# A change to a kernel

A Trainium2 kernel in Tile. Each change is traced through the code before it is run; then its result is given, and at the end why.

## The inputs

From the reference program:

~~~python
D_MODEL = 1024
BATCH = 1
SEQ = 512
DEPTH = 2
HEAD_DIM = 64
SWA_HEADS = 6
SWA_KV_HEADS = 2
SWA_GROUP = SWA_HEADS // SWA_KV_HEADS
SWA_WINDOW = 128
DIL_WINDOWS = (128, 512, 2048)
DIL_RATES = (1, 4, 16)
DIL_GROUPS = 3
DIL_HEADS_PER_GROUP = 2
DIL_HEADS = DIL_GROUPS * DIL_HEADS_PER_GROUP
MEM_HEADS = 4
MEM_LEN = 256
N_BUCKETS = 32
MAX_DISTANCE = 2048
SELF_HEADS = SWA_HEADS + DIL_HEADS
FFN_DIM = 2816
BLOCK = 128
N_BRANCH = 3
N_SANDWICH = 6
EPS = 1e-6
A_Q = SWA_HEADS * HEAD_DIM
A_KV = SWA_KV_HEADS * HEAD_DIM
B_W = DIL_HEADS * HEAD_DIM
C_W = MEM_HEADS * HEAD_DIM
P_IN = A_Q + 2 * A_KV + 3 * B_W + C_W
kernel_name = "hybrid_swa_dilated_memory_macaron_block"
_drawn_inputs = setup_inputs
def setup_inputs(seed: int = 0) -> dict:
    key = jax.random.key(seed)
    ks = jax.random.split(key, 20)
    f32 = jnp.float32
    def nrm(k, shape, fan_in):
        return jax.random.normal(k, shape, f32) * (fan_in ** -0.5)
    return {
        "x": jax.random.normal(ks[0], (BATCH, SEQ, D_MODEL), f32),
        "mem": jax.random.normal(ks[1], (BATCH, MEM_LEN, D_MODEL), f32),
        "rel_bias": 0.5 * jax.random.normal(ks[2], (N_BUCKETS, SELF_HEADS), f32),
        "norm_gain": 1.0 + 0.05 * jax.random.normal(ks[3], (DEPTH, N_SANDWICH, D_MODEL), f32),
        "mem_norm_gain": 1.0 + 0.05 * jax.random.normal(ks[4], (DEPTH, D_MODEL), f32),
        "w_ffn1_in": nrm(ks[5], (DEPTH, D_MODEL, 2 * FFN_DIM), D_MODEL),
        "w_ffn1_out": nrm(ks[6], (DEPTH, FFN_DIM, D_MODEL), FFN_DIM),
        "w_in": nrm(ks[7], (DEPTH, D_MODEL, P_IN), D_MODEL),
        "sinks": 0.5 * jax.random.normal(ks[8], (DEPTH, SWA_HEADS), f32),
        "w_mem_kv": nrm(ks[9], (DEPTH, D_MODEL, 2 * C_W), D_MODEL),
        "w_gate": nrm(ks[10], (DEPTH, D_MODEL, N_BRANCH * D_MODEL), D_MODEL),
        "b_gate": 0.01 * jax.random.normal(ks[11], (DEPTH, N_BRANCH, D_MODEL), f32),
        "w_br_a": nrm(ks[12], (DEPTH, A_Q, D_MODEL), A_Q),
        "w_br_b": nrm(ks[13], (DEPTH, B_W, D_MODEL), B_W),
        "w_br_c": nrm(ks[14], (DEPTH, C_W, D_MODEL), C_W),
        "w_o": nrm(ks[15], (DEPTH, D_MODEL, D_MODEL), D_MODEL),
        "w_ffn2_in": nrm(ks[16], (DEPTH, D_MODEL, 2 * FFN_DIM), D_MODEL),
        "w_ffn2_out": nrm(ks[17], (DEPTH, FFN_DIM, D_MODEL), FFN_DIM),
    }
def setup_inputs(seed=0):
    import zlib
    import numpy as np
    out = dict(_drawn_inputs(seed))
    spreads = {}
    factors = {'sinks': 5.46, 'b_gate': 8.0}
    for name, (base, spread) in spreads.items():
        noise = np.random.default_rng([zlib.crc32(name.encode()), seed]).standard_normal(out[name].shape)
        drawn = base * np.exp(spread * noise) if base else spread * noise
        out[name] = __import__('jax').numpy.asarray(drawn.astype(out[name].dtype))
    for name, factor in factors.items():
        out[name] = (out[name] * factor).astype(out[name].dtype)
    return out
~~~

## The kernel

This version passes the check below. Parts that the changes do not touch are left out, as marked.

~~~python
from contextlib import ExitStack, contextmanager
import concourse.bass as bass
import concourse.tile as tile
from concourse import mybir
from concourse._compat import with_exitstack
F32 = mybir.dt.float32
F32R = mybir.dt.float32r
AF = mybir.ActivationFunctionType
ALU = mybir.AluOpType
PSUM = bass.MemoryType.PSUM
P = 128
S = 512
HF = 256
KD = 8
DEPTH = 2
EPS = 1e-6
N_BIG, N_RAW, N_WH, N_WL = 53, 4, 5, 5
AHEAD = 400
NEG = -1e30
CHUNKS = ((0, 8), (8, 8), (16, 6))
C_ID, C_J, C_Z1, C_Z2, C_M1, C_M2, C_N = 0, 128, 256, 388, 528, 532, 536
NA, NB1, NB2 = 383, 255, 63
O_A, O_B0, O_B1, O_B2 = 0, 383, 766, 1021
N_OH = 1084
@with_exitstack
def trunk(ctx, tc, xT, memT, rel, gains, mgains, sinks, bgate, w1i, w1o, wz, wkv, wg, wbr, wo, w2i, w2o,
          cst, oneh, out):
    nc = tc.nc
    def pool(name, bufs, space=None):
        kw = {"space": space} if space is not None else {}
        return ctx.enter_context(tc.tile_pool(name=name, bufs=bufs, **kw))
    const = pool("const", 1)
    xpool = pool("xpool", 1)
    big = pool("big", N_BIG)
    raw = pool("raw", N_RAW)
    whp = pool("whp", N_WH)
    wlp = pool("wlp", N_WL)
    scr = pool("scr", 16)
    sml = pool("sml", 4)
    mmp = pool("mmp", 4, PSUM)
    scp = pool("scp", 2, PSUM)
    ptp = pool("ptp", 1, PSUM)
    op = pool("op", 1, PSUM)
    dram = pool("dram", 1, bass.MemoryType.DRAM)
    def bank(pool_, name):
        return pool_.tile([P, 512], F32, tag="b", name=name)
    @contextmanager
    def prio(delta):
        at = tc.cur_priority
        tc.cur_priority = max(0, at + delta)
        yield
        tc.cur_priority = at
    cs = const.tile([P, C_N], F32, name="cs")
    nc.gpsimd.dma_start(cs, cst)
    ident = cs[:, C_ID:C_ID + P]
    ones = const.tile([P, 1], F32, name="ones")
    nc.vector.memset(ones, 1.0)
    mhalf = const.tile([P, 8], F32, name="mhalf")
    nc.vector.memset(mhalf, -0.5)
    gt = const.tile([P, DEPTH * 6 * KD], F32, name="gt")
    nc.gpsimd.dma_start(gt, gains)
    mg = const.tile([P, DEPTH * KD], F32, name="mg")
    nc.gpsimd.dma_start(mg, mgains)
    bg = const.tile([P, DEPTH * 24], F32, name="bg")
    nc.gpsimd.dma_start(bg, bgate)
    sk = const.tile([P, DEPTH * 6], F32, name="sk")
    nc.gpsimd.dma_start(sk, bass.AP(tensor=sinks.tensor, offset=sinks.offset, ap=[[0, P], [1, DEPTH * 6]]))
    X = []
    for f in range(KD):
        t = xpool.tile([P, S], F32, tag=f"x{f}", name=f"x{f}")
        nc.sync.dma_start(t[:, :HF], xT[f * P:(f + 1) * P, :HF])
        X.append(t)
    with prio(AHEAD):
        for f in range(KD):
            nc.gpsimd.dma_start(X[f][:, HF:], xT[f * P:(f + 1) * P, HF:])
    nc.vector.tensor_scalar(bg, bg, 0.5, None, op0=ALU.mult)
    for l in range(DEPTH):
        for n in (1, 5):
            c = (l * 6 + n) * KD
            nc.vector.tensor_scalar(gt[:, c:c + KD], gt[:, c:c + KD], 0.5, None, op0=ALU.mult)
    def gcol(l, n, f):
        c = (l * 6 + n) * KD + f
        return gt[:, c:c + 1]
    def load(units, inter=False):
        kt, n = units[0][0].shape[1:]
        step = 1024 // n
        spans = [(k0, min(step, kt - k0)) for k0 in range(0, kt, step)]
        res = [[] for _ in units]
        order = [(u, sp) for sp in spans for u in range(len(units))] if inter else \
            [(u, sp) for u in range(len(units)) for sp in spans]
        with prio(-AHEAD):
            for u, (k0, kk) in order:
                src, nm = units[u]
                c = kk * n
                r = raw.tile([P, 1024], F32, tag="raw", name=f"raw_{nm}_{k0}")
                h = whp.tile([P, 1024], F32R, tag="wh", name=f"wh_{nm}_{k0}")
                lo = wlp.tile([P, 1024], F32R, tag="wl", name=f"wl_{nm}_{k0}")
                nc.sync.dma_start(r[:, :c].rearrange("p (k n) -> p k n", n=n), src[:, k0:k0 + kk])
                nc.scalar.copy(h[:, :c], r[:, :c])
                nc.vector.tensor_tensor(lo[:, :c], r[:, :c], h[:, :c].bitcast(F32), op=ALU.subtract)
                for k in range(kk):
                    res[u].append((h[:, k * n:(k + 1) * n], lo[:, k * n:(k + 1) * n]))
        return res
    def split(src, nm, scale=None):
        h = big.tile([P, S], F32R, tag="b", name="h_" + nm)
        lo = big.tile([P, S], F32R, tag="b", name="l_" + nm)
        if scale is None:
            nc.scalar.copy(h, src)
            nc.vector.tensor_tensor(lo, src, h.bitcast(F32), op=ALU.subtract)
        else:
            nc.scalar.activation(h, src, AF.Copy, scale=scale)
            nc.vector.scalar_tensor_tensor(lo, src, scale, h.bitcast(F32), op0=ALU.mult, op1=ALU.subtract)
        return h, lo
    def mm3(dst, w, wc, x, tok, first, last):
        wh, wl = w
        xh, xl = x
        nc.tensor.matmul(dst, wh[:, wc], xh[:, tok], start=first, stop=False)
        nc.tensor.matmul(dst, wh[:, wc], xl[:, tok], start=False, stop=False)
        nc.tensor.matmul(dst, wl[:, wc], xh[:, tok], start=False, stop=last)
    ALL = slice(0, S)
    HALVES = (slice(0, HF), slice(HF, S))
    def cols(j):
        return slice(j * P, (j + 1) * P)
    def group(specs, xs, tok, kouter, nm):
        n = tok.stop - tok.start
        per = 512 // n
        res = []
        for i in range(len(specs)):
            if i % per == 0:
                b = bank(mmp, f"{nm}{i}")
            res.append(b[:, i % per * n:(i % per + 1) * n])
        K = len(xs)
        if kouter:
            order = [(k, i) for k in range(K) for i in range(len(specs))]
        else:
            order = [(k, i) for i in range(len(specs)) for k in range(K)]
        for k, i in order:
            w, j = specs[i]
            mm3(res[i], w[k], cols(j), xs[k], tok, k == 0 and (not kouter or i % per == 0),
                k == K - 1 and (not kouter or i % per == per - 1))
        return res
    def rstd_cols(accs, n, nm):
        c = n // P
        st = bank(ptp, "st_" + nm)
        for i in range(c):
            for j, a in enumerate(accs):
                nc.tensor.matmul(st[:, i:i + 1], a[:, i * P:(i + 1) * P], ones, start=j == 0,
                                 stop=j == len(accs) - 1)
        v = sml.tile([P, 4], F32, tag="var", name="var_" + nm)
        nc.vector.tensor_scalar(v[:, :c], st[:, :c], 1.0 / (KD * P), EPS, op0=ALU.mult, op1=ALU.add)
        r = sml.tile([P, 4], F32, tag="rstd", name="rstd_" + nm)
        nc.gpsimd.tensor_tensor(r[:, :c], v[:, :c], mhalf[:, :c], op=ALU.pow)
        return r
    def rows(colv, c, nm):
        b = bank(scp, "row_" + nm)
        for i in range(c):
            nc.tensor.matmul(b[:, i * P:(i + 1) * P], colv[:, i:i + 1].to_broadcast([P, P]), ident,
                             start=True, stop=True)
        return b
    def square(src, nm):
        q = scr.tile([P, HF], F32, tag="s", name="sq_" + nm)
        nc.scalar.activation(q, src, AF.Square)
        return q
    def sumsq(acc, src, nm):
        q = square(src, nm)
        if acc is not None:
            nc.gpsimd.tensor_tensor(q, acc, q, op=ALU.add)
        return q
    class Hs:
        pass
    def new_h(nm):
        h = Hs()
        h.t = [(big.tile([P, S], F32R, tag="b", name=f"hh{k}_{nm}"),
                big.tile([P, S], F32R, tag="b", name=f"hl{k}_{nm}")) for k in range(KD)]
        h.R = big.tile([P, S], F32, tag="b", name="R_" + nm)
        return h
    def pre_tile(h, f, tok, l, n):
        hh, hl = h.t[f]
        g = gcol(l, n, f)
        nc.scalar.activation(hh[:, tok], X[f][:, tok], AF.Copy, scale=g)
        nc.vector.scalar_tensor_tensor(hl[:, tok], X[f][:, tok], g, hh[:, tok].bitcast(F32),
                                       op0=ALU.mult, op1=ALU.subtract)
    def pre_stat(h, tok, nm):
        acc = None
        for f in range(KD):
            acc = sumsq(acc, X[f][:, tok], nm)
        b = rows(rstd_cols([acc], HF, nm), 2, nm)
        nc.scalar.copy(h.R[:, tok], b[:, :HF])
    def post_tile(Y, b, f, tok, l, n):
        t = scr.tile([P, HF], F32, tag="s", name="upd")
        nc.vector.scalar_tensor_tensor(t, Y[f][:, tok], gcol(l, n, f), b[:, :HF], op0=ALU.mult, op1=ALU.mult)
        nc.vector.tensor_tensor(X[f][:, tok], X[f][:, tok], t, op=ALU.add)
    def tail(Y, accs, specs, xs, l, n, nxt, nm, finish):
        h = new_h(nm) if nxt is not None else None
        stats = []
        for i, tok in enumerate(HALVES):
            got = group(specs, xs, tok, True, f"y{i}_{nm}")
            acc, rest = accs[i], []
            for j, p in enumerate(got):
                finish(4 + j, tok, p)
                if j < 2:
                    acc = sumsq(acc, Y[4 + j][:, tok], nm)
                else:
                    rest.append(square(Y[4 + j][:, tok], nm))
            stats.append([acc] + rest)
        for i, tok in enumerate(HALVES):
            b = rows(rstd_cols(stats[i], HF, f"p{i}{nm}"), 2, f"p{i}{nm}")
            for f in range(KD):
                post_tile(Y, b, f, tok, l, n)
                if nxt is not None:
                    pre_tile(h, f, tok, nxt[0], nxt[1])
                else:
                    nc.sync.dma_start(out[f * P:(f + 1) * P, tok], X[f][:, tok])
            if nxt is not None:
                pre_stat(h, tok, f"q{i}{nm}")
        return h
    def ffn(l, h, wi, wout, n_post, nxt, nm):
        Y = [None] * KD
        accs = None
        for ci, (c0, cn) in enumerate(CHUNKS):
            U = []
            for g in range(c0 // 2, (c0 + cn) // 2):
                first = g == 0
                wa, wb = load([(wi[l, g, 0], f"a{g}{nm}"), (wi[l, g, 1], f"b{g}{nm}")], first)
                xs = h.t
                specs = [(wa, 0), (wa, 1), (wb, 0), (wb, 1)]
                uu = [big.tile([P, S], F32, tag="b", name=f"u{g}{j}{nm}") for j in range(2)]
                for tok in (HALVES if first else (ALL,)):
                    n = tok.stop - tok.start
                    got = group(specs, xs, tok, first, f"ab{g}{nm}")
                    for j in range(2):
                        pa, pb = got[j], got[2 + j]
                        s = big.tile([P, S], F32, tag="b", name="s")
                        nc.vector.tensor_tensor(s[:, :n], pa, h.R[:, tok], op=ALU.mult)
                        nc.scalar.activation(s[:, :n], s[:, :n], AF.Silu)
                        nc.gpsimd.tensor_tensor(s[:, :n], s[:, :n], h.R[:, tok], op=ALU.mult)
                        nc.vector.tensor_tensor(uu[j][:, tok], pb, s[:, :n], op=ALU.mult)
                for j in range(2):
                    U.append(split(uu[j], f"u{g}{j}{nm}"))
            lastc = ci == len(CHUNKS) - 1
            def finish(f, tok, p, ci=ci):
                if ci == 0:
                    if Y[f] is None:
                        Y[f] = big.tile([P, S], F32, tag="b", name=f"y{f}{nm}")
                    nc.scalar.copy(Y[f][:, tok], p)
                else:
                    nc.vector.tensor_tensor(Y[f][:, tok], Y[f][:, tok], p, op=ALU.add)
            for fg in range(2):
                w = load([(wout[l, fg, :, c0:c0 + cn, :], f"o{ci}{fg}{nm}")])[0]
                specs = [(w, j) for j in range(4)]
                if lastc and fg == 1:
                    h = tail(Y, accs, specs, U, l, n_post, nxt, nm, finish)
                else:
                    got = group(specs, U, ALL, fg == 0, f"y{ci}{fg}{nm}")
                    for j, p in enumerate(got):
                        finish(4 * fg + j, ALL, p)
                    if lastc:
                        accs = [None, None]
                        for f in range(4):
                            for i, tok in enumerate(HALVES):
                                accs[i] = sumsq(accs[i], Y[f][:, tok], nm)
        return h
    h = new_h("s")
    for tok in HALVES:
        for f in range(KD):
            pre_tile(h, f, tok, 0, 0)
        pre_stat(h, tok, f"s{tok.start}")
    Rm = const.tile([P, HF], F32, name="Rm")
    rm = const.tile([P, 2], F32, name="rm")
    def mem_tile(f, nm):
        t = scr.tile([P, HF], F32, tag="s", name=f"mem{f}{nm}")
        nc.sync.dma_start(t, memT[f * P:(f + 1) * P, :])
        return t
    def mem_norm():
        acc = None
        for f in range(KD):
            acc = sumsq(acc, mem_tile(f, "n"), "m")
        r = rstd_cols([acc], HF, "m")
        nc.vector.tensor_copy(rm, r[:, :2])
        b = rows(r, 2, "m")
        nc.scalar.copy(Rm, b[:, :HF])
    def memory(l):
        hs = []
        for f in range(KD):
            m = mem_tile(f, f"l{l}")
            t = big.tile([P, 2, HF], F32R, tag="b", name=f"mh{f}{l}")
            g = mg[:, l * KD + f:l * KD + f + 1]
            nc.scalar.activation(t[:, 0], m, AF.Copy, scale=g)
            nc.vector.scalar_tensor_tensor(t[:, 1], m, g, t[:, 0].bitcast(F32), op0=ALU.mult, op1=ALU.subtract)
            hs.append((t[:, 0], t[:, 1]))
        kc = big.tile([P, 2, HF], F32, tag="b", name=f"kc{l}")
        vc = big.tile([P, 2, HF], F32, tag="b", name=f"vc{l}")
        w = load([(wkv[l, 0], f"kc{l}")])[0]
        got = group([(w, 0), (w, 1)], hs, slice(0, HF), False, f"kc{l}")
        for j in range(2):
            nc.vector.tensor_tensor(kc[:, j], got[j], Rm, op=ALU.mult)
        w = load([(wkv[l, 1], f"vc{l}")])[0]
        b = bank(mmp, f"vc{l}")
        for j in range(2):
            p = b[:, j * HF:(j + 1) * HF]
            for k in range(KD):
                mm3(p, hs[k], cols(j), w[k], slice(0, HF), k == 0, k == KD - 1)
            nc.scalar.activation(vc[:, j], p, AF.Copy, scale=rm[:, j:j + 1])
        return kc, vc
    bt = dram.tile([5, P, S], F32, name="bt")
    def tables():
        tb = scr.tile([33, 12], F32, tag="tb", name="tb", bufs=1)
        nc.vector.memset(tb, 1.0)
        nc.gpsimd.dma_start(tb[:32], rel)
        vec = dram.tile([12, 384], F32, name="vec")
        for i, (o, n, h0, nh) in enumerate(((O_A, NA, 0, 6), (O_B0, NA, 6, 2), (O_B1, NB1, 8, 2),
                                            (O_B2, NB2, 10, 2))):
            oh = big.tile([P, S], F32, tag="b", name=f"oh{i}")
            nc.gpsimd.dma_start(oh[:33, :n], oneh[:, o:o + n])
            p = bank(scp, f"vec{i}")
            nc.tensor.matmul(p[:nh, :n], tb[:, h0:h0 + nh], oh[:33, :n], start=True, stop=True)
            v = big.tile([P, S], F32, tag="b", name=f"vec{i}")
            nc.vector.tensor_copy(v[:nh, :n], p[:nh, :n])
            nc.gpsimd.dma_start(vec[h0:h0 + nh, :n], v[:nh, :n])
        for hd in range(12):
            w = 256 if hd < 8 else P
            bf = big.tile([P, S], F32, tag="b", name=f"bf{hd}")
            if hd < 10:
                src = bass.AP(tensor=vec.tensor, offset=vec.offset + hd * 384, ap=[[1, P], [1, w]])
                nc.gpsimd.dma_start(bf[:, :w], src)
            else:
                nc.vector.memset(bf[:, :w], NEG)
                src = bass.AP(tensor=vec.tensor, offset=vec.offset + hd * 384, ap=[[1, 32], [1, 32]])
                for q in range(4):
                    nc.gpsimd.dma_start(bf[32 * q:32 * q + 32, 32 * (3 - q):32 * (4 - q)], src)
            p = bank(scp, f"b{hd}")
            nc.tensor.matmul(p[:, :w], cs[:, C_J:C_J + P], bf[:, :w], start=True, stop=True)
            t = scr.tile([P, 256], F32, tag="s", name=f"bias{hd}")
            nc.scalar.copy(t[:, :w], p[:, :w])
            pair, at = (hd % 3, hd // 3 * 256) if hd < 6 else (3, (hd - 6) * 256) if hd < 8 else (4, (hd - 8) * P)
            nc.gpsimd.dma_start(bt[pair, :, at:at + w], t[:, :w])
    def mix(l, h, nm):
        Z = {}
        KC, VC = memory(l)
        BT = []
        for i in range(5):
            t = big.tile([P, S], F32, tag="b", name=f"bias{i}{nm}")
            nc.sync.dma_start(t, bt[i])
            BT.append(t)
        def z_out(names, got, tok):
            n = tok.stop - tok.start
            for nme, p in zip(names, got):
                kind = nme[0]
                rate = {"qb1": 4, "kb1": 4, "vb1": 4, "qb2": 16, "kb2": 16, "vb2": 16}.get(nme, 1)
                if nme not in Z:
                    Z[nme] = big.tile([P, S], F32, tag="b", name=f"{nme}{nm}")
# ... lines 352 to 360 left out
        def z_group(units, halves):
            names = [n for _, ns in units for n in ns]
            w = load([(wz[l, u], f"z{u}{nm}") for u, _ in units], halves)
            specs = [(x, j) for x in w for j in range(2)]
            for tok in (HALVES if halves else (ALL,)):
                got = group(specs, h.t, tok, halves, f"z{units[0][0]}{nm}")
                z_out(names, got, tok)
        def token_major(nme):
            p = bank(ptp, "vt" + nme)
            for i in range(4):
                nc.tensor.transpose(p[:, cols(i)], Z[nme][:, cols(i)], ident)
            v = big.tile([P, S], F32, tag="b", name=f"V{nme}{nm}")
            nc.scalar.copy(v, p)
            return v
        def soft(nblk, src, bias, scol, name):
            mx = sml.tile([P, 4], F32, tag="mx", name="mx" + name, bufs=6)
            for i, (sp, w) in enumerate(src):
                if bias is not None:
                    s = scr.tile([P, 256], F32, tag="s", name="s" + name)
# ... lines 380 to 385 left out
            nm_ = sml.tile([P, 4], F32, tag="nm", name="nm" + name, bufs=6)
# ... lines 387 to 391 left out
        def exps(src, nm_, name):
            d = sml.tile([P, 4], F32, tag="d", name="d" + name, bufs=6)
            res = []
            for i, (sp, w) in enumerate(src):
                e = scr.tile([P, 256], F32, tag="s", name="e" + name)
                nc.scalar.activation(e[:, :w], sp, AF.Exp, bias=nm_[:, i:i + 1], accum_out=d[:, i:i + 1])
                res.append((e[:, :w], w))
            return res, d
        def transposed(pt, name):
            pieces = [e[:, c:c + P] for e, w in pt for c in range(0, w, P)]
            res = []
            for b0 in range(0, len(pieces), 4):
                n = min(4, len(pieces) - b0)
                b = bank(ptp, f"pt{b0}{name}")
                for i in range(n):
                    nc.tensor.transpose(b[:, cols(i)], pieces[b0 + i], ident)
                t = big.tile([P, S], F32, tag="b", name=f"pt{name}")
                nc.scalar.copy(t[:, :n * P], b[:, :n * P])
                res += [t[:, cols(i)] for i in range(n)]
            return res
        def banded(qt, kt, g, name):
            q, k = qt[64 * g:64 * g + 64], kt[64 * g:64 * g + 64]
            b0, b1 = bank(scp, "sa" + name), bank(scp, "sb" + name)
            src = []
            for b, bk, o in ((0, b0, 0), (1, b0, P), (2, b1, 0), (3, b1, 256)):
                k0 = max(b - 1, 0) * P
                w = (b + 1) * P - k0
                nc.tensor.matmul(bk[:, o:o + w], q[:, cols(b)], k[:, k0:k0 + w], start=True, stop=True)
                src.append((bk[:, o:o + w], w))
            return src
        def own(qt, kt, g, name):
            q, k = qt[64 * g:64 * g + 64], kt[64 * g:64 * g + 64]
            b0 = bank(scp, "so" + name)
            src = []
            for b in range(4):
                nc.tensor.matmul(b0[:, cols(b)], q[:, cols(b)], k[:, cols(b)], start=True, stop=True)
                src.append((b0[:, cols(b)], P))
            return src
        def norm_p(pt, rd):
            for i, (e, w) in enumerate(pt):
                nc.gpsimd.tensor_scalar(e, e, rd[:, i:i + 1], 1.0, op0=ALU.mult, op1=ALU.mult)
        def pv(o, g, V, vcol, T, kind):
            i = 0
            for b in range(4):
                ks = [b] if kind == "own" else ([0] if b == 0 else [b - 1, b]) if kind == "band" else [0, 1]
                for j, kb in enumerate(ks):
                    lhs = V[:, kb * P + vcol:kb * P + vcol + 64] if kind != "mem" else V[:, kb, vcol:vcol + 64]
                    nc.tensor.matmul(o[64 * g:64 * g + 64, cols(b)], lhs, T[i], start=(j == 0),
                                     stop=(j == len(ks) - 1))
                    i += 1
        OT = {}
        def attend_mem():
            for j in range(2):
                o = bank(op, f"om{j}{nm}")
                for g in range(2):
# ... lines 447 to 457 left out
                    rd = sml.tile([P, 4], F32, tag="rd", name="rd" + name, bufs=6)
# ... lines 459 to 462 left out
        def attend_swa(va):
            for j in range(3):
                o = bank(op, f"oa{j}{nm}")
                for g in range(2):
# ... lines 467 to 472 left out
                    es = sml.tile([P, 4], F32, tag="es", name="es" + name)
                    nc.scalar.activation(es, nm_, AF.Exp, bias=scol)
                    nc.vector.tensor_tensor(d, d, es, op=ALU.add)
                    rd = sml.tile([P, 4], F32, tag="rd", name="rd" + name, bufs=6)
# ... lines 477 to 480 left out
        def attend_dil(V):
            st = sml.tile([P, 3, 4, 2, 2], F32, tag="st", name="st" + nm, bufs=1)
            os_ = []
            for gi in range(3):
# ... lines 485 to 496 left out
                t = big.tile([P, S], F32, tag="b", name=f"ob{gi}{nm}")
# ... lines 498 to 500 left out
            for gi in (1, 2):
                p = bank(ptp, f"nat{gi}{nm}")
                for r in range(4):
                    m = sml.tile([P, 4, 4], F32, tag="nm4", name=f"nm4{gi}{r}{nm}")
# ... lines 505 to 509 left out
                t = sml.tile([P, 4, 2, 2], F32, tag="nat", name=f"nat{gi}{nm}")
                nc.vector.tensor_copy(t.rearrange("p b s j -> p (b s j)"), p[:, :16])
                nat.append(t)
            lo = sml.tile([P, 4, 2], F32, tag="lo", name="lo" + nm)
            nc.vector.tensor_tensor(lo, nat[0][:, :, 0], nat[1][:, :, 0], op=ALU.min)
            nc.vector.tensor_tensor(lo, lo, nat[2][:, :, 0], op=ALU.min)
            wgt = sml.tile([P, 3, 4, 2], F32, tag="wgt", name="wgt" + nm)
# ... lines 517 to 519 left out
            den = sml.tile([P, 3, 4, 2], F32, tag="den", name="den" + nm)
# ... lines 521 to 524 left out
            rd = sml.tile([P, 4, 2], F32, tag="rdb", name="rdb" + nm)
            nc.vector.reciprocal(rd, den[:, 0])
            for gi in range(3):
                nc.vector.tensor_tensor(wgt[:, gi], wgt[:, gi], rd, op=ALU.mult)
                b = bank(scp, f"F{gi}{nm}")
                for i in range(4):
                    lhs = sml.tile([P, 2, 64], F32, tag="fl", name=f"fl{gi}{i}{nm}")
# ... lines 532 to 534 left out
                ob = big.tile([P, S], F32, tag="b", name=f"obn{gi}{nm}")
# ... lines 536 to 552 left out
        G = {}
        def gate(fp, br):
            w = load([(wg[l, fp, br], f"g{fp}{br}{nm}")])[0]
            got = group([(w, 0), (w, 1)], h.t, ALL, False, f"g{fp}{br}{nm}")
            for j in range(2):
                f = 2 * fp + j
                t = big.tile([P, S], F32, tag="b", name=f"g{f}{br}{nm}")
                nc.vector.tensor_tensor(t, got[j], h.R, op=ALU.mult)
                c = l * 24 + br * 8 + f
                nc.scalar.activation(t, t, AF.Tanh, bias=bg[:, c:c + 1], scale=0.5)
                G[f, br] = t
        MH = []
        order = [("a", 0), ("a", 1), ("a", 2), ("b", 0), ("b", 1), ("b", 2), ("c", 0), ("c", 1)]
        spans = {0: (0, 3), 1: (3, 6), 2: (6, 8)}
        for fp in range(4):
# ... lines 568 to 570 left out
            for j in range(2):
                f = 2 * fp + j
                acc = None
                for br in (2, 0, 1):
                    k0, k1 = spans[br]
                    p = group([(w[k0:k1], j)], [OT[o] for o in order[k0:k1]], ALL, False, f"p{f}{br}{nm}")[0]
                    t = G.pop((f, br))
                    nc.vector.scalar_tensor_tensor(t, t, 1.0, p, op0=ALU.add, op1=ALU.mult)
                    if acc is None:
                        acc = t
                    else:
                        nc.gpsimd.tensor_tensor(acc, acc, t, op=ALU.add)
                MH.append(split(acc, f"m{f}{nm}", scale=0.5))
        Y = [big.tile([P, S], F32, tag="b", name=f"ym{f}{nm}") for f in range(KD)]
        def finish(f, tok, p):
            nc.scalar.copy(Y[f][:, tok], p)
        for fg in range(2):
            w = load([(wo[l, fg], f"wo{fg}{nm}")])[0]
            specs = [(w, j) for j in range(4)]
            if fg == 0:
                got = group(specs, MH, ALL, False, f"yo{nm}")
                accs = [None, None]
                for j, p in enumerate(got):
                    finish(j, ALL, p)
                    for i, tok in enumerate(HALVES):
                        accs[i] = sumsq(accs[i], Y[j][:, tok], nm)
            else:
                return tail(Y, accs, specs, MH, l, 3, (l, 4), "w" + nm, finish)
    mem_norm()
    tables()
    for l in range(DEPTH):
        h = ffn(l, h, w1i, w1o, 1, (l, 2), f"A{l}")
        h = mix(l, h, f"M{l}")
        nxt = (l + 1, 0) if l + 1 < DEPTH else None
        h = ffn(l, h, w2i, w2o, 5, nxt, f"B{l}")
_EDGES = [0, 1, 2, 3, 4, 5, 6, 7, 8, 9, 10, 11, 12, 13, 14, 15, 16, 22, 30, 40, 54, 73, 99, 134, 182, 246, 332,
          450, 609, 825, 1117, 1513]
def _constants():
    import numpy as np
    p = np.arange(P)[:, None]
    x = np.arange(P)[None, :]
    cs = np.zeros((P, C_N), np.float32)
    cs[:, C_ID:C_ID + P] = p == x
    cs[:, C_J:C_J + P] = p == 127 - x
    y = np.arange(131)[None, :] - 3
    cs[:, C_Z1:C_Z1 + 131] = (y >= 0) & (y % 4 == 0) & (p % 32 == y // 4)
    y = np.arange(140)[None, :] - 12
    cs[:, C_Z2:C_Z2 + 140] = y == 16 * (p % 32 % 8) + p // 32
    b = np.arange(4)[None, :]
    cs[:, C_M1:C_M1 + 4] = p // 32 == b
    cs[:, C_M2:C_M2 + 4] = p % 32 // 8 == b
    oh = np.zeros((33, N_OH), np.float32)
    for o, n, top, rate, most in ((O_A, NA, 255, 1, 127), (O_B0, NA, 255, 1, 128), (O_B1, NB1, 127, 4, 127),
                                  (O_B2, NB2, 31, 16, 31)):
        for i in range(n):
            d = top - i
            if 0 <= d <= most:
                oh[sum(d * rate >= e for e in _EDGES) - 1, o + i] = 1.0
            else:
                oh[32, o + i] = NEG
    return cs, oh
def kernel(**inputs):
    import numpy as np
    import concourse.bacc as _bacc
    from concourse.bass_utils import run_bass_kernel_spmd as _run
    a = {k: np.asarray(v) for k, v in inputs.items()}
    L = DEPTH
    cs, oh = _constants()
    def ffn_in(w):
        return w.reshape(L, 8, P, 2, 11, 256).transpose(0, 4, 3, 2, 1, 5)
    def ffn_out(w):
        return w.reshape(L, 22, P, 2, 512).transpose(0, 3, 2, 1, 4)
    wi = a["w_in"].reshape(L, 8, P, 2048)
    qa = wi[..., :384].reshape(L, 8, P, 2, 3, 64).transpose(0, 1, 2, 4, 3, 5).reshape(L, 8, P, 3, P)
    rest = wi[..., 384:].reshape(L, 8, P, 13, P)
    ka, va, qb, kb, vb, qc = (rest[:, :, :, i:j] for i, j in ((0, 1), (1, 2), (2, 5), (5, 8), (8, 11), (11, 13)))
    order = [qc, qa, ka, va, qb[:, :, :, 0:1], kb[:, :, :, 0:1], vb[:, :, :, 0:1], qb[:, :, :, 1:2],
             kb[:, :, :, 1:2], vb[:, :, :, 1:2], qb[:, :, :, 2:3], kb[:, :, :, 2:3], vb[:, :, :, 2:3]]
    wz = np.concatenate(order, axis=3).reshape(L, 8, P, 8, 256).transpose(0, 3, 2, 1, 4)
    bra = a["w_br_a"].reshape(L, 2, 3, 64, 1024).transpose(0, 2, 1, 3, 4).reshape(L, 384, 1024)
    br = np.concatenate([bra, a["w_br_b"], a["w_br_c"]], axis=1)
# ... lines 652 to 672 left out
    ins, args = {}, []
    for name, v in arrays.items():
        v = np.ascontiguousarray(v)
        ins[f"in_{name}"] = v
        args.append(nc.dram_tensor(f"in_{name}", v.shape, mybir.dt.from_np(v.dtype), kind="ExternalInput").ap())
    args.append(nc.dram_tensor("out_xT", (1024, S), F32, kind="ExternalOutput").ap())
# ... lines 679 to 683 left out
~~~

## The check

Each version is built for the chip and then run in the instruction-level simulator with its race detector on. The run must end, and the outputs must be finite and agree with the reference within bounds. A version can fail by a data race, a semaphore race, a deadlock, NaN or inf, wrong values, a read of memory that it has not written, or a refusal by the build. The simulator fills memory that was never written with NaN and refuses most reads of bytes that still belong to an earlier tile. Tile gives a tile its slot at its first write; tiles of one tag take their slots in the order in which the code first writes them, while other ready work may be reordered; a deadlock over slots is found when the kernel is built.

## Change 1, to the kernel above

~~~diff
--- before.py
+++ after.py
@@ -1,3 +1,4 @@
+import heapq
 from contextlib import ExitStack, contextmanager
 import concourse.bass as bass
 import concourse.tile as tile
@@ -22,55 +23,240 @@
 NA, NB1, NB2 = 383, 255, 63
 O_A, O_B0, O_B1, O_B2 = 0, 383, 766, 1021
 N_OH = 1084
+class Plan:
+    ENGINES = ("tensor", "vector", "scalar", "gpsimd", "sync")
+    class _Engine:
+        def __init__(self, plan, name):
+            self._plan, self._name = plan, name
+        def __getattr__(self, op):
+            return lambda *a, **k: self._plan._record(self._name, op, a, k)
+    class _Pool:
+        def __init__(self, plan, pool, bufs, reserve):
+            self.plan, self.pool, self.bufs, self.reserve = plan, pool, bufs, reserve
+        def tile(self, shape, dtype, name, tag="t", bufs=None):
+            kw = {} if bufs is None else {"bufs": bufs}
+            t = self.pool.tile(shape, dtype, tag=tag, name=name, **kw)
+            self.plan.home[t.tensor.name] = (self.pool.name if hasattr(self.pool, "name") else id(self.pool), tag)
+            self.plan.slots[self.plan.home[t.tensor.name]] = bufs or self.bufs
+            self.plan.reserve[self.plan.home[t.tensor.name]] = self.reserve
+            return t
+    def __init__(self, tc, ctx):
+        self.tc, self.ctx = tc, ctx
+        self.ops, self.hist = [], {}
+        self.home, self.slots, self.reserve = {}, {}, {}
+        self.rank = 0
+        for e in self.ENGINES:
+            setattr(self, e, Plan._Engine(self, e))
+    def pool(self, name, bufs, space=None, reserve=None):
+        kw = {"space": space} if space is not None else {}
+        return Plan._Pool(self, self.ctx.enter_context(self.tc.tile_pool(name=name, bufs=bufs, **kw)), bufs, reserve)
+    @contextmanager
+    def ranked(self, delta):
+        at = self.rank
+        self.rank = max(0, at + delta)
+        yield
+        self.rank = at
+    @staticmethod
+    def _box(ap):
+        dims = [tuple(d) for d in ap.ap]
+        width = dims[0][0]
+        t = ap.tensor
+        if ap.space in (PSUM, bass.MemoryType.DRAM) or len(dims) < 2 or not width:
+            return t.name, 0, 1 << 40, 0, 1 << 40
+        p, f = divmod(ap.offset, width)
+        return t.name, p, p + dims[0][1], f, f + 1 + sum(s * (c - 1) for s, c in dims[1:])
+    @staticmethod
+    def _width(ap):
+        n = 1
+        for _, c in list(ap.ap)[1:]:
+            n *= c
+        return n
+    def _record(self, engine, op, a, k):
+        is_ap = lambda v: hasattr(v, "ap") and hasattr(v, "tensor")
+        outs = [k["out"]] if "out" in k else [a[0]]
+        ins = [v for v in a[0 if "out" in k else 1:] if is_ap(v)]
+        ins += [v for n, v in k.items() if n not in ("out", "accum_out") and is_ap(v)]
+        if k.get("accum_out") is not None:
+            outs.append(k["accum_out"])
+        i = len(self.ops)
+        preds, tiles = set(), set()
+        for group, write in ((ins, False), (outs, True)):
+            for ap in group:
+                if ap.tensor.name not in self.home:
+                    continue
+                name, p0, p1, f0, f1 = self._box(ap)
+                tiles.add(name)
+                old = self.hist.setdefault(name, [])
+                keep = []
+                for e in old:
+                    j, w, q0, q1, g0, g1 = e
+                    hit = p0 < q1 and q0 < p1 and f0 < g1 and g0 < f1
+                    if hit and (write or w) and j != i:
+                        preds.add(j)
+                    if not (write and p0 <= q0 and q1 <= p1 and f0 <= g0 and g1 <= f1):
+                        keep.append(e)
+                keep.append((i, write, p0, p1, f0, f1))
+                self.hist[name] = keep
+        cost = self._cost(engine, op, outs, ins, k)
+        self.ops.append((engine, op, a, k, cost, preds, [t for t in tiles if t in self.home], self.rank))
+        self.rank += 1
+    def _cost(self, engine, op, outs, ins, k):
+        n = max(self._width(v) for v in outs + ins)
+        if op == "dma_start":
+            size = 1
+            for _, c in outs[0].ap:
+                size *= c
+            return (70 if engine == "sync" else 1000), 2000 + size * 4 / 330
+        if engine == "tensor":
+            n = self._width(outs[0])
+            t = max(n / 2.4, 54) * (4 if op == "matmul" and ins[0].dtype == F32 and n > 1 else 1)
+            return t, t + 180
+        psum = any(v.space == PSUM for v in outs + ins)
+        if engine == "scalar":
+            t = 100 + 0.833 * n + 93 * sum(is_ for is_ in (hasattr(k.get("scale"), "ap"), hasattr(k.get("bias"), "ap"),
+                                                         k.get("accum_out") is not None))
+        elif engine == "vector":
+            slow = {"tensor_copy": 1.04 if psum else 0.52, "tensor_scalar": 1.04 if psum else 0.52, "memset": 0.3,
+                    "reciprocal": 8.4}
+            t = 70 + slow.get(op, 1.04) * n
+        else:
+            t = 630 if k.get("op") == ALU.pow else 100 + {"tensor_tensor": 2.2, "tensor_copy": 3.4}.get(op, 0.91) * n
+        return t, t + 130
+    def run(self):
+        ops = self.ops
+        n = len(ops)
+        succ = [[] for _ in range(n)]
+        wait = [0] * n
+        uses, first = {}, {}
+        for i, (_, _, _, _, _, preds, tiles, rank) in enumerate(ops):
+            wait[i] = len(preds)
+            for j in preds:
+                succ[j].append(i)
+            for t in tiles:
+                uses[t] = uses.get(t, 0) + 1
+                first.setdefault(t, (rank, i))
+        queue = {}
+        for t, r in sorted(first.items(), key=lambda x: x[1]):
+            queue.setdefault(self.home[t], []).append(t)
+        head = {h: 0 for h in queue}
+        free = {h: self.slots[h] for h in queue}
+        placed = set()
+        ready = {e: [] for e in self.ENGINES}
+        idle = {e: 0.0 for e in self.ENGINES}
+        dma = 0.0
+        events, order, now = [], [], 0.0
+        def fits(i):
+            need = {}
+            for t in ops[i][6]:
+                if t not in placed:
+                    need.setdefault(self.home[t], []).append(t)
+            for h, ts in need.items():
+                if free[h] < len(ts):
+                    return False
+                front = queue[h][head[h]] in ts
+                r = self.reserve[h]
+                if not front and (r is None or free[h] - len(ts) < r):
+                    return False
+            return True
+        for i in range(n):
+            if not wait[i]:
+                heapq.heappush(ready[ops[i][0]], (ops[i][7], i))
+        while len(order) < n:
+            moved = False
+            for e in self.ENGINES:
+                if idle[e] > now:
+                    continue
+                skipped, got = [], None
+                while ready[e] and len(skipped) < 24:
+                    x = heapq.heappop(ready[e])
+                    if fits(x[1]):
+                        got = x[1]
+                        break
+                    skipped.append(x)
+                for x in skipped:
+                    heapq.heappush(ready[e], x)
+                if got is None:
+                    continue
+                moved = True
+                busy, done = ops[got][4]
+                if ops[got][1] == "dma_start":
+                    dma = max(dma, now) + done - 2000
+                    done = dma + 2000 - now
+                idle[e] = now + busy
+                order.append(got)
+                for t in ops[got][6]:
+                    if t not in placed:
+                        placed.add(t)
+                        h = self.home[t]
+                        free[h] -= 1
+                        while head[h] < len(queue[h]) and queue[h][head[h]] in placed:
+                            head[h] += 1
+                heapq.heappush(events, (now + busy, 0, got))
+                heapq.heappush(events, (now + done, 1, got))
+            if moved:
+                continue
+            if not events:
+                raise RuntimeError("no operation can go on")
+            now = events[0][0]
+            while events and events[0][0] <= now:
+                _, kind, i = heapq.heappop(events)
+                for j in succ[i]:
+                    same = ops[j][0] == ops[i][0] and ops[i][1] != "dma_start"
+                    if same == (kind == 0):
+                        wait[j] -= 1
+                        if not wait[j]:
+                            heapq.heappush(ready[ops[j][0]], (ops[j][7], j))
+                if kind:
+                    for t in ops[i][6]:
+                        uses[t] -= 1
+                        if not uses[t]:
+                            free[self.home[t]] += 1
+        self.length = now
+        with self.tc.manual_schedule():
+            for i in order:
+                e, op, a, k = ops[i][:4]
+                getattr(getattr(self.tc.nc, e), op)(*a, **k)
 @with_exitstack
 def trunk(ctx, tc, xT, memT, rel, gains, mgains, sinks, bgate, w1i, w1o, wz, wkv, wg, wbr, wo, w2i, w2o,
           cst, oneh, out):
-    nc = tc.nc
-    def pool(name, bufs, space=None):
-        kw = {"space": space} if space is not None else {}
-        return ctx.enter_context(tc.tile_pool(name=name, bufs=bufs, **kw))
-    const = pool("const", 1)
-    xpool = pool("xpool", 1)
-    big = pool("big", N_BIG)
+    nc = Plan(tc, ctx)
+    pool = nc.pool
+    const = pool("const", 1, reserve=0)
+    xpool = pool("xpool", 1, reserve=0)
+    big = pool("big", N_BIG, reserve=8)
     raw = pool("raw", N_RAW)
     whp = pool("whp", N_WH)
     wlp = pool("wlp", N_WL)
-    scr = pool("scr", 16)
-    sml = pool("sml", 4)
+    scr = pool("scr", 16, reserve=4)
+    sml = pool("sml", 4, reserve=1)
     mmp = pool("mmp", 4, PSUM)
     scp = pool("scp", 2, PSUM)
     ptp = pool("ptp", 1, PSUM)
     op = pool("op", 1, PSUM)
-    dram = pool("dram", 1, bass.MemoryType.DRAM)
+    dram = pool("dram", 1, bass.MemoryType.DRAM, reserve=0)
     def bank(pool_, name):
         return pool_.tile([P, 512], F32, tag="b", name=name)
-    @contextmanager
-    def prio(delta):
-        at = tc.cur_priority
-        tc.cur_priority = max(0, at + delta)
-        yield
-        tc.cur_priority = at
-    cs = const.tile([P, C_N], F32, name="cs")
+    cs = const.tile([P, C_N], F32, tag="cs", name="cs")
     nc.gpsimd.dma_start(cs, cst)
     ident = cs[:, C_ID:C_ID + P]
-    ones = const.tile([P, 1], F32, name="ones")
+    ones = const.tile([P, 1], F32, tag="ones", name="ones")
     nc.vector.memset(ones, 1.0)
-    mhalf = const.tile([P, 8], F32, name="mhalf")
+    mhalf = const.tile([P, 8], F32, tag="mhalf", name="mhalf")
     nc.vector.memset(mhalf, -0.5)
-    gt = const.tile([P, DEPTH * 6 * KD], F32, name="gt")
+    gt = const.tile([P, DEPTH * 6 * KD], F32, tag="gt", name="gt")
     nc.gpsimd.dma_start(gt, gains)
-    mg = const.tile([P, DEPTH * KD], F32, name="mg")
+    mg = const.tile([P, DEPTH * KD], F32, tag="mg", name="mg")
     nc.gpsimd.dma_start(mg, mgains)
-    bg = const.tile([P, DEPTH * 24], F32, name="bg")
+    bg = const.tile([P, DEPTH * 24], F32, tag="bg", name="bg")
     nc.gpsimd.dma_start(bg, bgate)
-    sk = const.tile([P, DEPTH * 6], F32, name="sk")
+    sk = const.tile([P, DEPTH * 6], F32, tag="sk", name="sk")
     nc.gpsimd.dma_start(sk, bass.AP(tensor=sinks.tensor, offset=sinks.offset, ap=[[0, P], [1, DEPTH * 6]]))
     X = []
     for f in range(KD):
         t = xpool.tile([P, S], F32, tag=f"x{f}", name=f"x{f}")
         nc.sync.dma_start(t[:, :HF], xT[f * P:(f + 1) * P, :HF])
         X.append(t)
-    with prio(AHEAD):
+    with nc.ranked(AHEAD):
         for f in range(KD):
             nc.gpsimd.dma_start(X[f][:, HF:], xT[f * P:(f + 1) * P, HF:])
     nc.vector.tensor_scalar(bg, bg, 0.5, None, op0=ALU.mult)
@@ -88,7 +274,7 @@
         res = [[] for _ in units]
         order = [(u, sp) for sp in spans for u in range(len(units))] if inter else \
             [(u, sp) for u in range(len(units)) for sp in spans]
-        with prio(-AHEAD):
+        with nc.ranked(-AHEAD):
             for u, (k0, kk) in order:
                 src, nm = units[u]
                 c = kk * n
@@ -192,7 +378,7 @@
         nc.vector.tensor_tensor(X[f][:, tok], X[f][:, tok], t, op=ALU.add)
     def tail(Y, accs, specs, xs, l, n, nxt, nm, finish):
         h = new_h(nm) if nxt is not None else None
-        stats = []
+        rs = []
         for i, tok in enumerate(HALVES):
             got = group(specs, xs, tok, True, f"y{i}_{nm}")
             acc, rest = accs[i], []
@@ -202,19 +388,19 @@
                     acc = sumsq(acc, Y[4 + j][:, tok], nm)
                 else:
                     rest.append(square(Y[4 + j][:, tok], nm))
-            stats.append([acc] + rest)
+            rs.append(rows(rstd_cols([acc] + rest, HF, f"p{i}{nm}"), 2, f"p{i}{nm}"))
         for i, tok in enumerate(HALVES):
-            b = rows(rstd_cols(stats[i], HF, f"p{i}{nm}"), 2, f"p{i}{nm}")
             for f in range(KD):
-                post_tile(Y, b, f, tok, l, n)
+                post_tile(Y, rs[i], f, tok, l, n)
                 if nxt is not None:
                     pre_tile(h, f, tok, nxt[0], nxt[1])
                 else:
                     nc.sync.dma_start(out[f * P:(f + 1) * P, tok], X[f][:, tok])
-            if nxt is not None:
+        if nxt is not None:
+            for i, tok in enumerate(HALVES):
                 pre_stat(h, tok, f"q{i}{nm}")
         return h
-    def ffn(l, h, wi, wout, n_post, nxt, nm):
+    def ffn(l, h, wi, wout, n_post, nxt, nm, aside=None):
         Y = [None] * KD
         accs = None
         for ci, (c0, cn) in enumerate(CHUNKS):
@@ -237,6 +423,8 @@
                         nc.vector.tensor_tensor(uu[j][:, tok], pb, s[:, :n], op=ALU.mult)
                 for j in range(2):
                     U.append(split(uu[j], f"u{g}{j}{nm}"))
+                if g == 1 and aside is not None:
+                    aside()
             lastc = ci == len(CHUNKS) - 1
             def finish(f, tok, p, ci=ci):
                 if ci == 0:
@@ -265,8 +453,8 @@
         for f in range(KD):
             pre_tile(h, f, tok, 0, 0)
         pre_stat(h, tok, f"s{tok.start}")
-    Rm = const.tile([P, HF], F32, name="Rm")
-    rm = const.tile([P, 2], F32, name="rm")
+    Rm = const.tile([P, HF], F32, tag="Rm", name="Rm")
+    rm = const.tile([P, 2], F32, tag="rm", name="rm")
     def mem_tile(f, nm):
         t = scr.tile([P, HF], F32, tag="s", name=f"mem{f}{nm}")
         nc.sync.dma_start(t, memT[f * P:(f + 1) * P, :])
@@ -281,13 +469,15 @@
         nc.scalar.copy(Rm, b[:, :HF])
     def memory(l):
         hs = []
-        for f in range(KD):
-            m = mem_tile(f, f"l{l}")
-            t = big.tile([P, 2, HF], F32R, tag="b", name=f"mh{f}{l}")
-            g = mg[:, l * KD + f:l * KD + f + 1]
-            nc.scalar.activation(t[:, 0], m, AF.Copy, scale=g)
-            nc.vector.scalar_tensor_tensor(t[:, 1], m, g, t[:, 0].bitcast(F32), op0=ALU.mult, op1=ALU.subtract)
-            hs.append((t[:, 0], t[:, 1]))
+        with nc.ranked(-AHEAD):
+            for f in range(KD):
+                m = mem_tile(f, f"l{l}")
+                t = big.tile([P, 2, HF], F32R, tag="b", name=f"mh{f}{l}")
+                g = mg[:, l * KD + f:l * KD + f + 1]
+                nc.scalar.activation(t[:, 0], m, AF.Copy, scale=g)
+                nc.vector.scalar_tensor_tensor(t[:, 1], m, g, t[:, 0].bitcast(F32), op0=ALU.mult,
+                                               op1=ALU.subtract)
+                hs.append((t[:, 0], t[:, 1]))
         kc = big.tile([P, 2, HF], F32, tag="b", name=f"kc{l}")
         vc = big.tile([P, 2, HF], F32, tag="b", name=f"vc{l}")
         w = load([(wkv[l, 0], f"kc{l}")])[0]
@@ -302,12 +492,12 @@
                 mm3(p, hs[k], cols(j), w[k], slice(0, HF), k == 0, k == KD - 1)
             nc.scalar.activation(vc[:, j], p, AF.Copy, scale=rm[:, j:j + 1])
         return kc, vc
-    bt = dram.tile([5, P, S], F32, name="bt")
+    bt = dram.tile([5, P, S], F32, tag="bt", name="bt")
     def tables():
         tb = scr.tile([33, 12], F32, tag="tb", name="tb", bufs=1)
         nc.vector.memset(tb, 1.0)
         nc.gpsimd.dma_start(tb[:32], rel)
-        vec = dram.tile([12, 384], F32, name="vec")
+        vec = dram.tile([12, 384], F32, tag="vec", name="vec")
         for i, (o, n, h0, nh) in enumerate(((O_A, NA, 0, 6), (O_B0, NA, 6, 2), (O_B1, NB1, 8, 2),
                                             (O_B2, NB2, 10, 2))):
             oh = big.tile([P, S], F32, tag="b", name=f"oh{i}")
@@ -596,13 +786,15 @@
                         accs[i] = sumsq(accs[i], Y[j][:, tok], nm)
             else:
                 return tail(Y, accs, specs, MH, l, 3, (l, 4), "w" + nm, finish)
-    mem_norm()
-    tables()
+    def aside():
+        mem_norm()
+        tables()
     for l in range(DEPTH):
-        h = ffn(l, h, w1i, w1o, 1, (l, 2), f"A{l}")
+        h = ffn(l, h, w1i, w1o, 1, (l, 2), f"A{l}", aside if l == 0 else None)
         h = mix(l, h, f"M{l}")
         nxt = (l + 1, 0) if l + 1 < DEPTH else None
         h = ffn(l, h, w2i, w2o, 5, nxt, f"B{l}")
+    nc.run()
 _EDGES = [0, 1, 2, 3, 4, 5, 6, 7, 8, 9, 10, 11, 12, 13, 14, 15, 16, 22, 30, 40, 54, 73, 99, 134, 182, 246, 332,
           450, 609, 825, 1117, 1513]
 def _constants():
~~~

### Trace

1. Hunks in order.
 - Adds `heapq` and `Plan`, which records every engine call, derives predecessors from access boxes, list-schedules against a slot model, and emits under `tc.manual_schedule()`.
 - `trunk`: `nc = Plan(tc, ctx)`. Reserves: big 8, scr 4, sml 1, const/xpool/dram 0; raw, whp, wlp and PSUM none. Const tiles get explicit tags.
 - `prio` becomes `nc.ranked` at the X second halves and in `load`.
 - `tail`: both `rows` banks (scp) are made inside the first loop; `pre_stat` moves after both post loops.
 - `ffn` gets `aside`, called after g == 1.
 - `memory`: the mh loop runs at rank -400.
 - `bt`, `vec`: tags added. `mem_norm`/`tables` move into `aside`; `nc.run()` is last.

2. Tags. `def tile(self, shape, dtype, name, tag="t", bufs=None)` would put untagged tiles of a one-buffer pool in one slot. cs, ones, mhalf, gt, mg, bg, sk, Rm, rm, bt and vec all now carry their own tag, and X has `x{f}`. None falls into "t".

3. Does the record see every operand? `ins` takes AP positionals after the first plus AP keywords; `outs` takes `a[0]` or `out`, plus `accum_out`. Scalars such as `rd[:, i:i + 1]` or `scale=g` are APs and are caught. The matmul output is a write over the whole PSUM tile, so accumulations in one bank keep recorded order. DRAM tiles box as whole, so `vec` through `bass.AP(tensor=vec.tensor, ...)` still follows its writers by tensor name.

4. Can the box lose an order? For `[P,512]`, width is 512 and `divmod(ap.offset, width)` gives partition and column. `to_broadcast` of one column (`colv[:, i:i + 1]` in `rows`) has step 0, giving a one-column box, which is the true read. A strided write has a box larger than its bytes and may delete an older entry, but that older entry was first added to `preds` by `hit`, so a later reader is ordered transitively through the new write. F32R to F32 bitcast keeps the element size. No missing edge is seen.

5. Can emission deadlock in Tile? `free` rises only when `uses[t]` reaches 0, after every use of a tile has been emitted and modelled done. A new tile is thus first written, in emitted order, after all uses of the tile whose slot it takes. Every wait on an in-order engine points backward. This rests on tensor names being distinct per tile; repeated names such as `name="s"` and `name="upd"` are keyed by `t.tensor.name`, and the printed lines do not show how that name is made. This remains a doubt.

6. Can the planner itself stop ("no operation can go on")? First the rank clip. Rank before the g=0 load: 7 constants, 8 X loads, 5 scalings, 2×38 for the initial halves, total 96. `max(0, 96-400)` gives ranks 0..11. After g=0: 2×104 + 4, rank 308, so the g=1 load also gets 0..11. The whp queue becomes g0t0, g1t0, g0t1, g1t1, g0t2, g1t2, g0t3, g1t3 over 5 slots with strict front order. g0 needs t3 for k 4..7 of wb. Slots are full at g0t2.

7. Is that a deadlock? g=0 runs in HALVES with `kouter`. Half 0 takes mmp banks 1 and 2, half 1 banks 3 and 4 of 4. Half 1's k 0..3 depends only on h, t0 and t1, not on half 0. Both halves therefore finish k 0..3, t0 and t1 reach zero uses, g1t2 and g0t3 take those slots, and k 4..7 proceeds. g1t3 follows when t2 frees. raw needs only its copy and subtract. It moves.

8. Later loads: a load has at most 12 ranks and consecutive loads have at least 48 matmuls between them, so raw order equals code order. g=2 comes after `aside`, whose extra ranks lift it clear of 11.

9. The 24-skip window. Raw DMAs have no predecessor, so all are ready and blocked on sync. A sync DMA at rank R sits behind raws of ranks below R, whose uses lie within 400 ranks beyond. One raw tile serves 8 blocks × 3 matmuls = 24 ranks, so about 17 raws. That is under 24, so X, mem and bias loads are reached when needed.

10. scp in `tail`: p0 and p1 hold both buffers. Releasing p0 needs only vector work on Y and X; q0 comes later in the same queue, after p0's readers. Both `rows` are written before `post_tile` reads `rs[i]`. ptp takes p0, p1, q0, q1 in turn. With `pre_stat` last, X halves are final for each `tok` when read. This closes.

11. `aside` and dependencies: g == 1 occurs once in the l = 0 call. It is recorded before `memory(0)`, so Rm, rm and `bt` have recorded writers even though mh has a low rank; mh reads only mem and mg.

12. Big slots with out-of-order placement. In chunk 1 at g=7: h 17, Y 8, U 12 = 37, free 16. The mh tiles could take 8 early, leaving 8. g=7 then needs two u, two s, then splits: two u and two s reach 49; s frees, the splits go on and each u frees after its split, so 53 is not exceeded. The chunk 1 output needs no new big tile and frees 16 U. In chunk 2's tail: Y 8, U 12, mh 8, plus BT; the groups need no new slot, free U, and the 17 new h tiles then fit.

13. scr with reserve 4. A banded head has four `s` tiles, then `e` tiles after the maximum. scp order places the older head's `s` first, and later heads may take slots only while 4 remain; e0..e3 of the older head are then the front and have slots.

14. Mixing: attend_dil, attend_mem, attend_swa, soft, z_out and kernel are partly left out, so big occupancy in mix, with G tiles placed early, cannot be totalled. Early G is bounded: mmp banks are placed in order, and the banks of the branch matmuls wait for OT, so roughly 6 G tiles get ahead while 8 slots stay reserved.

15. Legality. Engines and operands of the printed calls are unchanged; GpSimd still gets only SBUF operands for its arithmetic, as the Trainium skill's PSUM page demands. A bank's first start still precedes its other matmuls, by the whole-bank write chain, so the first clear of written-bits stays first.

16. Weighing. No printed line yields a lost order or a cycle. The riskiest new access is a tile placed ahead of its queue; `if not front and (r is None or free[h] - len(ts) < r)` together with the backward-only emission closes it. What remains is a planner stop in the unprinted mix section, or unshown tensor naming. A pass is forecast.

Verdict before the run: it passes the check (chance of passing: 75 in 100).

### Result

The version passed the check.

## Why change 1 passed

A near version produced NaN or inf:

~~~text
NonfiniteError: vec_223 has 32768 nan elements, 100%
~~~

From that version to this one:

~~~diff
--- before.py
+++ after.py
@@ -62,5 +62,5 @@
         width = dims[0][0]
         t = ap.tensor
-        if type(t).__name__ == "DRamTensorHandle" or len(dims) < 2 or not width or ap.space == PSUM:
+        if ap.space in (PSUM, bass.MemoryType.DRAM) or len(dims) < 2 or not width:
             return t.name, 0, 1 << 40, 0, 1 << 40
         p, f = divmod(ap.offset, width)
@@ -83,5 +83,5 @@
         for group, write in ((ins, False), (outs, True)):
             for ap in group:
-                if type(ap.tensor).__name__ == "DRamTensorHandle":
+                if ap.tensor.name not in self.home:
                     continue
                 name, p0, p1, f0, f1 = self._box(ap)
~~~

The riskiest place is the DRAM scratch in `tables()`. `vec` is written by `nc.gpsimd.dma_start(vec[h0:h0 + nh, :n], v[:nh, :n])` and read back through a hand-built `bass.AP(tensor=vec.tensor, ...)`. `Plan` re-emits calls in its own order, so only a recorded predecessor keeps the load behind the store.

Two lines keep it: `if ap.tensor.name not in self.home` tracks pool tiles in DRAM and drops only kernel arguments, and `ap.space in (PSUM, bass.MemoryType.DRAM)` boxes them whole.

The near version decided both by the type name `DRamTensorHandle`. If `vec` had that type, it was not recorded at all. If it had another, the load's first step of 1 became the width: for `hd` = 1 the box starts at row 384, while the stores lie in rows 0 to 11, so no overlap. Either way the edge is lost, and the load can be emitted while the store still waits for its matmul and copy.

The 32768 elements equal 128 × 256, the size of one `bf[:, :w]` load with `hd < 8`; 100% NaN means none of it was written. Which of the two mechanisms acted is not run. In the earlier kernel, calls reached Tile in code order, so its own tracking saw the store first. The deciding rule is from code and message.

On a chip. No chip run of this version is shown, and a pass in the simulator leaves that open.

The trace in hindsight. Step 3 decided it: "DRAM tiles box as whole" and the edge follows the tensor name, exactly what the near version lacked.

Step 8 is false in part: "whose extra ranks lift it clear of 11". After g=1 the rank is 308 + 96 + 8 + 4 = 416, so the g=2 load starts at 16 or more even without `aside`.

Step 9's 17 leaves out the eight `mem_tile` loads that `memory` now also ranks by `-AHEAD`; its margin below 24 was not shown.

Step 5's naming doubt is settled by the pass; the message's `vec_223` likely shows an added suffix. Steps 13 and 14 rested on left-out lines and estimates; the pass settles that the planner did not stop there.

To carry over. When a change records calls and re-emits them in a new order, check that tiles in DRAM, including those read through a hand-built access pattern, enter its dependency record with a box that overlaps their writers'.
